# A change to a kernel

A Trainium2 kernel in raw Bass. Each change is traced through the code before it is run; then its result is given, and at the end why.

## The inputs

From the reference program:

~~~python
D_MODEL = 1024
BATCH = 1
SEQ = 256
DEPTH = 2
N_EVEN = (DEPTH + 1) // 2
N_ODD = DEPTH // 2
DIFF_HEADS = 4
DIFF_QK_DIM = 64
DIFF_V_DIM = 2 * DIFF_QK_DIM
ATTN_Q_BLOCK = 128
MOBA_HEADS = 4
MOBA_HEAD_DIM = 128
MOBA_BLOCK = 256
MOBA_TOPK = 3
MOBA_Q_CHUNK = 64
DIFF_QK_W = DIFF_HEADS * 2 * DIFF_QK_DIM
DIFF_V_W = DIFF_HEADS * DIFF_V_DIM
MOBA_W = MOBA_HEADS * MOBA_HEAD_DIM
HY_IN_W = 2 * DIFF_QK_W + DIFF_V_W + 3 * MOBA_W
HY_MIX_W = DIFF_V_W + MOBA_W
GLA_HEADS = 4
GLA_K_W = D_MODEL // 2
GLA_V_W = D_MODEL
GLA_DK = GLA_K_W // GLA_HEADS
GLA_DV = GLA_V_W // GLA_HEADS
GLA_GATE_RANK = 16
GLA_GATE_NORM = 16.0
GLA_CHUNK = 64
GLA_IN_W = 2 * GLA_K_W + 2 * GLA_V_W + GLA_GATE_RANK
D_FF = 4 * D_MODEL
ROPE_THETA = 10000.0
LN_EPS = 1e-5
RMS_EPS = 1e-5
DEEPNORM_ALPHA = (2 * DEPTH) ** 0.25
DEEPNORM_BETA = (8 * DEPTH) ** -0.25
N_MIXERS = 2
N_ATTN_LAYERS = (DEPTH + 1) // 2
N_POOL_LAYERS = DEPTH // 2
GRID_W = 64
EPS = 1e-6
HEAD_DIM = 64
N_KV_HEADS = 4
def setup_inputs(seed=0):
    out = dict(first_inputs(seed))
    for name, value in second_inputs(seed + 1).items():
        if name != "x":
            out[name + "_2"] = value
    return out
def setup_inputs(seed=0):
    import zlib
    import numpy as np
    out = dict(_drawn_inputs(seed))
    spreads = {}
    factors = {'diff_subln': 8.0,
     'gla_b_gate': 8.0,
     'gla_norm': 8.0,
     'attn_norm_2': 3.687,
     'attn_q_gain_2': 8.0,
     'attn_k_gain_2': 7.687,
     'xattn_norm_2': 7.551,
     'mem_norm_2': 5.282,
     'ffn_conv_b_2': 2.941}
    for name, (base, spread) in spreads.items():
        noise = np.random.default_rng([zlib.crc32(name.encode()), seed]).standard_normal(out[name].shape)
        drawn = base * np.exp(spread * noise) if base else spread * noise
        out[name] = jnp.asarray(drawn.astype(out[name].dtype))
    for name, factor in factors.items():
        out[name] = (out[name] * factor).astype(out[name].dtype)
    return out
~~~

## The kernel

This version passes the check below. Parts that the changes do not touch are left out, as marked.

~~~python
from contextlib import ExitStack
import numpy as np
import concourse.bass as bass
from concourse import mybir
from concourse.alu_op_type import AluOpType as ALU
ACT = mybir.ActivationFunctionType
AX = mybir.AxisListType.X
F32 = mybir.dt.float32
F32R = mybir.dt.float32r
BF16 = mybir.dt.bfloat16
U8 = mybir.dt.uint8
P = 128
D = 1024
T = 256
TT = T // P
KT = D // P
# ... lines 17 to 25 left out
SLAB = 2048
RING = 4
LOWS = 6
# ... lines 29 to 31 left out
GLA_COLS = 3088
# ... lines 33 to 60 left out
        self.s0, self.f0, self.r0 = Stage.slabs, Stage.frees, Stage.readies
# ... lines 62 to 70 left out
    st = {}
# ... lines 72 to 96 left out
    for name, stage in st.items():
# ... lines 98 to 118 left out
def build(nc, d):
    st, S = plan()
    out = d["out"]
    with ExitStack() as ctx:
# ... lines 123 to 126 left out
        wh = sb("wh", [P, RING, SLAB], F32R)
        wl = sb("wl", [P, LOWS, SLAB], F32R)
        raw = nc.alloc_sbuf_tensor_at("raw", [P, LOWS, SLAB], F32, offset=nc.sbuf_base - 4 * LOWS * SLAB)
# ... lines 130 to 168 left out
        pall = ctx.enter_context(nc.psum_tensor("ps", [P, 8, CH], F32))
        ps = [pall[:, i, :] for i in range(8)]
        xh, xl = xhl[:, :, 0, :], xhl[:, :, 1, :]
# ... lines 172 to 191 left out
        qk_hi = qk[:, 8:16, :].rearrange("p a b -> p (a b)")
        wup = qk_hi[:, 0:512]
        hlow = qk_hi[:, 1024:1280]
# ... lines 195 to 206 left out
        def bank2(b):
            return ps[b].rearrange("p (a t) -> p a t", t=T)
# ... lines 209 to 216 left out
        def pair(s, n):
            return [v.rearrange("p (k n) -> p k n", n=n) for v in (wh[:, s % RING, :], wl[:, s % LOWS, :])]
        def two(v, s):
            return v.rearrange("p h (n a s) -> p (h n) a s", a=2, s=s)
        raw_loaded = [sem(f"raw_loaded{i}") for i in range(LOWS)]
        wh_ready = sem("wh_ready")
        wl_ready = sem("wl_ready")
        slab_used = sem("slab_used")
        bank_free = sem("bank_free")
        bank_ready = sem("bank_ready")
        tr_done = sem("tr_done")
        xh_done = sem("xh_done")
# ... lines 229 to 242 left out
        pool_order = sem("pool_order")
# ... lines 244 to 295 left out
        gla_small = sem("gla_small")
        z_ready = sem("z_ready")
# ... lines 298 to 340 left out
        def cols(kind, j):
            return {"diff": 2 * j, "moba": 8 + 2 * j, "gqa": 4 * j, "x": 2 * j}[kind]
# ... lines 343 to 368 left out
        def _(sp):
            def load(s):
                if s >= LOWS:
                    sp.wait_ge(slab_used, s - LOWS + 1)
                sp.dma_start(raw[:, s % LOWS, :], d["w_slabs"][s]).then_inc(raw_loaded[s % LOWS], 16)
            H = SLAB // 2
            sp.dma_start(X[:, 0, :], d["x"][0, 0:P, :]).then_inc(x_loaded[0], 16)
            sp.dma_start(raw[:, 0, 0:H], d["w_slabs"][0, :, 0:H]).then_inc(half_loaded[0], 16)
            sp.dma_start(X[:, 1, :], d["x"][0, P:T, :]).then_inc(x_loaded[1], 16)
            sp.dma_start(raw[:, 0, H:SLAB], d["w_slabs"][0, :, H:SLAB]).then_inc(raw_loaded[0], 16)
            sp.dma_start(raw[:, 1, 0:H], d["w_slabs"][1, :, 0:H]).then_inc(half_loaded[1], 16)
            sp.dma_start(raw[:, 1, H:SLAB], d["w_slabs"][1, :, H:SLAB]).then_inc(raw_loaded[1], 16)
# ... lines 381 to 390 left out
        def _(pool):
# ... lines 392 to 398 left out
            def step(ins):
                order[0] += 1
                ins.then_inc(pool_order, 1)
                pool.wait_ge(pool_order, order[0])
# ... lines 403 to 422 left out
            small(subln[:, :], d["diff_subln"].unsqueeze(1))
# ... lines 424 to 439 left out
                sums, dst = rs[:, t, 0:8:2], rstd[:, t, 0:4]
                pool.wait_ge(diff_w, 4 * t + 4)
                step(nc.gpsimd.tensor_tensor(sums, sums, sums, ALU.mult))
                step(nc.gpsimd.tensor_scalar(sums, sums, P * EPS_RMS1, None, ALU.mult))
                pool.wait_ge(var_ready, norm_count("hy_heads", t))
                step(nc.gpsimd.tensor_tensor(dst, var[:, t, 0:4], sums, ALU.add))
                nc.gpsimd.tensor_tensor(dst, dst, mhalf[:, 0:4], ALU.pow).then_inc(rstd_ready, 1)
# ... lines 447 to 456 stand in the diff
            gain("ln_mix_g1", "ln_mix_b1")
            pool.wait_ge(b_copied, TT)
            for lv in range(1, len(LEVELS) + 2):
                s = (LEVELS + [P])[lv - 1]
                b2, e2 = two(ar(GL_B, 4, T), s), two(gE[:, lv % 2], s)
                mid = b2[:, :, 0, s - 1:s].to_broadcast([P, 4 * T // (2 * s), s])
                if lv >= 3:
                    pool.wait_ge(zlev_ready, lv - 2)
                ins = nc.gpsimd.tensor_tensor(e2[:, :, 0, :], mid, b2[:, :, 0, :], ALU.subtract)
                if s < P:
                    ins = nc.gpsimd.tensor_tensor(e2[:, :, 1, :], b2[:, :, 1, :], mid, ALU.subtract)
# ... lines 468 to 480 left out
            for k, (_, t, j) in enumerate(QK_PAIRS):
                p = ar(QK_P, 2, 4, T)[:, k % 2]
                pool.wait_ge(q_sums, k + 1)
                nc.gpsimd.tensor_tensor(p, p, rr[:, t, 4 * j:4 * j + 4].unsqueeze(2).to_broadcast([P, 4, T]), ALU.mult).then_inc(p_norm, 1)
# ... lines 485 to 487 left out
            def divide_x(l):
                for k, (_, t, j) in enumerate(XA_PAIRS):
                    p = ar(XA_P, 2, 2, T)[:, k % 2]
                    pool.wait_ge(x_sums, len(XA_PAIRS) * l + k + 1)
                    nc.gpsimd.tensor_tensor(p, p, rr[:, t, 2 * j:2 * j + 2].unsqueeze(2).to_broadcast([P, 2, T]), ALU.mult).then_inc(x_norm, 1)
# ... lines 493 to 523 left out
        def _(act):
            order = [0]
            def step(ins):
                order[0] += 1
                ins.then_inc(act_order, 1)
                act.wait_ge(act_order, order[0])
            def split(s, i=None, dstep=0):
                if s >= S:
                    return
                act.wait_ge(raw_loaded[s % LOWS], at(i, 16 * dstep // LOWS, 16 * (s // LOWS + 1)))
                if s >= RING:
                    act.wait_ge(slab_used, at(i, dstep, s - RING + 1))
                nc.scalar.activation(wh[:, s % RING, :], raw[:, s % LOWS, :], ACT.Copy).then_inc(wh_ready, 1)
            def prep(name, base=0, ts=range(TT)):
                for t in ts:
                    for half in range(2):
                        act.wait_ge(tr_done, 4 * PREPS.index(name) + 2 * t + half + 1)
                        dst, src = xh[:, 4 * half:4 * half + 4, t * P:(t + 1) * P], bank4(tr_bank(t, half, base, name))
                        if name == "hy_out" and half == 0:
                            act.wait_ge(subln_scaled, 1)
                            nc.scalar.activation(dst, src, ACT.Identity, scale=subln[:, 0:1]).then_inc(xh_done, 1)
                        else:
                            nc.scalar.activation(dst, src, ACT.Copy).then_inc(xh_done, 1)
            def copy_a(stage, k, dst, base=0, scale=1.0, ts=range(TT)):
                s = stage.s0 + k[1]
                for t in ts:
                    if t == 0:
                        act.wait_ge(bank_ready, stage.r0 + k[0] + 1)
                    else:
                        act.wait_ge(slab_used, s + 2)
                    nc.scalar.activation(dst(t), ps[base + 2 * (k[0] % 2) + t][:, :], ACT.Copy, scale=scale).then_inc(bank_free, 1)
            def copy_low(stage, j, dst, bank, scale=1.0):
                act.wait_ge(slab_used, stage.s0 + j + 1)
                nc.scalar.activation(dst, halves(bank)[1], ACT.Copy, scale=scale).then_inc(q_low, 1)
            def copy_b(stage, j, dst, scale=1.0, base=0):
                act.wait_ge(slab_used, stage.s0 + j + 1)
                nc.scalar.activation(dst, bank2(base + j % 4), ACT.Copy, scale=scale).then_inc(bank_free, 1)
# ... lines 561 to 567 left out
            def mem_prep(l):
                for t in range(TT):
                    for half in range(2):
                        act.wait_ge(mem_T, 4 * l + 2 * t + half + 1)
                        nc.scalar.activation(mT[:, 4 * half:4 * half + 4, 0, t * P:(t + 1) * P], bank4(4 + t + 2 * half), ACT.Copy).then_inc(mem_hi, 1)
            def fill_out(gap, k=0):
                i = FILL_GAPS.index(gap) + k
                l, kind, j = FILLS[i]
                act.wait_ge(slab_used, st["fill" + gap].s0 + k + 1)
# ... lines 577 to 579 left out
                nc.scalar.activation(dst, bank2(FILL_BANK[i]), ACT.Copy).then_inc(fill_done, 1)
# ... lines 581 to 583 left out
            def values_out(gap, ts=range(TT)):
                n = "EF".index(gap)
                for t in ts:
                    if t:
                        act.wait_ge(slab_used, st["fill" + gap].s0 + 2)
                    else:
                        act.wait_ge(fill_first, n + 1)
                    nc.scalar.activation(ar(XA_V, TT, D)[:, t, n * CH:(n + 1) * CH], ps[VALUE_GAPS[gap][t]][:, :], ACT.Copy).then_inc(fill_done, 1)
# ... lines 592 to 611 left out
            def softmax(pairs, q0, beside=None, before=None):
                def copy_pT(q):
# ... lines 614 to 620 left out
                    nc.scalar.activation(ar(HY_PT, 2, CH)[:, q % 2, 0:w], ps[ring(kind) + q % 2][:, 0:w], ACT.Copy).then_inc(wT_copied, 1)
# ... lines 622 to 639 left out
            def ffn(name, base):
# ... lines 641 to 643 left out
                def group(g, i=None):
                    up = s0 + 2 * g - 1 if g else s0
                    act.wait_ge(slab_used, at(i, TURN, up + 1))
                    nc.scalar.activation(r[:, g % 2].rearrange("p (a t) -> p a t", t=T), halves(2 * (g % 2))[1], ACT.Copy).then_inc(up_low, 1)
                    act.wait_ge(hid_sq, at(i, TURN // 2, base + g + 1))
                    nc.scalar.activation(hh[:, g % 2, :, :].rearrange("p k t -> p (k t)"), h[:, g % 2, :], ACT.Copy).then_inc(hid_hi, 1)
# ... lines 650 to 664 left out
            def conv(name, l, base, cbase):
# ... lines 666 to 669 left out
                def mid(part, dst, ft, e, i):
                    act.wait_ge(bank_free, at(i, 8, stage.f0 + 4 + e + 1))
# ... lines 672 to 676 left out
                def group(g, i=None):
# ... lines 678 to 681 left out
                    act.wait_ge(slab_used, at(i, 12, up + 1))
                    if g:
                        act.wait_ge(conv_tap, at(i, 16, 2 * (cbase + 2 * g - 1)))
                    nc.scalar.activation(u[:, 0], halves(0)[1], ACT.Copy).then_inc(up_low, 1)
# ... lines 686 to 690 left out
                    act.wait_ge(slab_used, at(i, 12, up + 2))
                    if g:
                        act.wait_ge(conv_tap, at(i, 16, 2 * (cbase + 2 * g)))
                    nc.scalar.activation(u[:, 1], halves(2)[1], ACT.Copy).then_inc(up_low, 1)
                    mid(1, cv[:, g % 2], FT2 + 2 * g, 2 * g + 1, i)
                    split(up + 1 + LOOKAHEAD, i, 12)
                    if g == CV_GROUPS - 1:
                        act.wait_ge(tail_sq, l + 1)
                        nc.scalar.activation(hh[:, g % 2, 0, :], h[:, g % 2, 0:T], ACT.Copy).then_inc(tail_hi, 1)
                        act.wait_ge(hid_sq, base + g + 1)
                        nc.scalar.activation(hh[:, g % 2, 1, :], h[:, g % 2, T:2 * T], ACT.Copy).then_inc(hid_hi, 1)
                    else:
                        act.wait_ge(hid_sq, at(i, 4, base + g + 1))
                        nc.scalar.activation(hh[:, g % 2, :, :].rearrange("p k t -> p (k t)"), h[:, g % 2, :], ACT.Copy).then_inc(hid_hi, 1)
# ... lines 705 to 716 left out
            def half_split(s, h):
                part = slice(h * SLAB // 2, (h + 1) * SLAB // 2)
                act.wait_ge(raw_loaded[s] if h else half_loaded[s], 16)
                nc.scalar.activation(wh[:, s, part], raw[:, s, part], ACT.Copy).then_inc(wh_ready if h else half_hi, 1)
# ... lines 721 to 740 left out
            nc.scalar.activation(cw[:, :, :, :].rearrange("p l a j -> p (l a j)"), ps[7][:, 0:16 * FT2], ACT.Copy).then_inc(cw_done, 1)
# ... lines 742 to 749 left out
            def block_heads(heads):
                act.wait_ge(moba_sums, 1)
                act.wait_ge(pv_done, Q_HY + 6)
                for h in heads:
                    ins = nc.scalar.activation(xn[:, 0, CH + h * P:CH + (h + 1) * P], ps[out_bank("moba", 0, 0)][:, h * P:(h + 1) * P], ACT.Copy,
# ... lines 755 to 770 left out
            fill_out("A")
            ffn("ffn0", 0)
            ln_squares(0)
            prep("gla", ts=(0,))
            splits(st["ffn0"], 2 * SQ_GROUPS - 1, 2 * SQ_GROUPS)
            prep("gla", ts=(1,))
            fill_out("B")
            splits(st["fillB"], 0, 1)
# ... lines 779 to 785 stand in the diff
            qk_copy(0)
            for t in range(TT):
                act.wait_ge(z_ready, t + 1)
                step(nc.scalar.activation(gTmp[:, t, :], ps[4 + t][:, :], ACT.Abs))
                step(nc.scalar.activation(gTmp[:, t, :], gTmp[:, t, :], ACT.Exp, scale=-1.0))
                nc.scalar.activation(gTmp[:, t, :], gTmp[:, t, :], ACT.Ln, bias=1.0).then_inc(ln_done, 1)
            for j in (1, 2):
                qk_copy(j)
            act.wait_ge(kv_stored, 16 * 2)
            for t in range(TT):
                act.wait_ge(b_ready, t + 1)
                nc.scalar.activation(ar(GL_B, 4, T)[:, :, t * P:(t + 1) * P], bank4(6 + t), ACT.Copy).then_inc(b_copied, 1)
# ... lines 798 to 814 left out
            for t in range(TT):
                rv = ar(A_NAT, TT, 2048)[:, t, D:2 * D]
                act.wait_ge(bank_free, g.f0 + 4 + 5 + 8)
                nc.scalar.activation(rv, rv, ACT.Silu).then_inc(r_act, 1)
                if t == 0:
                    act.wait_ge(lv_ready, 17)
                    nc.scalar.activation(ar(GL_A01, 4, P), bank4(4), ACT.Copy).then_inc(a01_done, 1)
# ... lines 822 to 842 left out
            def mem_values(c):
                g = st["kv1"]
                for t in range(TT):
                    if t:
                        act.wait_ge(slab_used, g.s0 + 4 + 2 * c)
# ... lines 848 to 863 left out
            for c, (h0, nh) in enumerate(QK_HEADS):
                splits(g, 2 * c, 2 * c + 2)
                copy_a(g, (c, 2 * c), lambda t: nat[:, t, QKV_COLS[c]:QKV_COLS[c] + CH], base=4)
                for t in range(TT):
                    e = 2 * c + t
                    act.wait_ge(bank_free, g.f0 + 4 + e + 1)
# ... lines 870 to 888 left out
            def copy_first(k):
# ... lines 890 to 892 left out
                nc.scalar.activation(gqa_pT(k)[:, 0:CH], ps[4][:, :], ACT.Copy).then_inc(q_first, 1)
# ... lines 894 to 912 left out
            for l in range(2):
# ... lines 914 to 919 left out
                def queries(j):
                    act.wait_ge(slab_used, g.s0 + j + 1)
                    nc.scalar.activation(q_hi[:, 2 * j:2 * j + 2, :], halves(2 * j)[0], ACT.Copy, scale=SCALE["x"]).then_inc(q_low, 1)
                def key_hi(j):
# ... lines 924 to 927 left out
                    else:
                        act.wait_ge(bank_free, st["kv1"].f0 + j - 1)
                    nc.scalar.activation(k_hi[:, 2 * j:2 * j + 2, :], k_piece(l, j), ACT.Copy).then_inc(k_high, 1)
                def value_hi(t):
# ... lines 932 to 935 left out
                    nc.scalar.activation(v_hi[:, t, :], ar(XA_V, TT, D)[:, t, :], ACT.Copy).then_inc(v_high, 1)
                def probs_hi(k):
# ... lines 938 to 940 left out
                    nc.scalar.activation(p_hi[:, k % 2, :], ps[2 + k % 2][:, :], ACT.Copy).then_inc(p_high, 1)
# ... lines 942 to 952 left out
                def heads_hi(h):
                    act.wait_ge(tr_done, 4 * PREPS.index(f"xo{l}") + h + 1)
                    nc.scalar.activation(xh[:, 2 * h:2 * h + 2, :], bank2(4 + h), ACT.Copy).then_inc(xh_done, 1)
# ... lines 956 to 993 left out
                if l == 0:
# ... lines 995 to 999 left out
                    for b in range(4):
                        act.wait_ge(pmix_ready, b + 1)
                        nc.scalar.activation(mix[:, 2 * b:2 * b + 2, :], bank2(4 + b), ACT.Copy).then_inc(pmix_done, 1)
# ... lines 1003 to 1014 left out
            act.wait_ge(x_ready, x_count("conv1"))
            nc.scalar.activation(xn[:, 1, CH:D], X[:, 1, CH:D], ACT.Square, scale=D ** -0.5, accum_out=var[:, 1, 1:2]).then_inc(var_ready, 1)
        @block.vector
        def _(dve):
            order = [0]
            def step(ins):
                order[0] += 1
# ... lines 1022 to 1031 stand in the diff
                for j in range(a, b):
                    split(stage.s0 + j + LOOKAHEAD)
            def prep(name, base=0, ts=range(TT)):
                for t in ts:
                    for half in range(2):
                        dve.wait_ge(xh_done, 4 * PREPS.index(name) + 2 * t + half + 1)
                        part = slice(4 * half, 4 * half + 4), slice(t * P, (t + 1) * P)
                        dst, src, hi = xl[:, part[0], part[1]], bank4(tr_bank(t, half, base, name)), xh[:, part[0], part[1]].bitcast(F32)
                        if name == "hy_out" and half == 0:
                            nc.vector.scalar_tensor_tensor(dst, src, subln[:, 0:1], hi, ALU.mult, ALU.subtract).then_inc(bank_free, 1)
                        else:
                            nc.vector.tensor_tensor(dst, src, hi, ALU.subtract).then_inc(bank_free, 1)
# ... lines 1044 to 1060 left out
            def mem_prep(l):
                for t in range(TT):
                    for half in range(2):
                        dve.wait_ge(mem_hi, 4 * l + 2 * t + half + 1)
                        part = slice(4 * half, 4 * half + 4), slice(t * P, (t + 1) * P)
                        nc.vector.tensor_tensor(mT[:, part[0], 1, part[1]], bank4(4 + t + 2 * half), mT[:, part[0], 0, part[1]].bitcast(F32),
                                                ALU.subtract).then_inc(mem_lo, 1)
            def ln_part(c, t, wait_ct, base=0):
                cs = slice(c * CH, (c + 1) * CH)
# ... lines 1070 to 1122 left out
            def wait_a(stage):
                def w(c, t):
                    if t == 0:
                        dve.wait_ge(bank_ready, stage.r0 + c + 1)
                    else:
                        dve.wait_ge(slab_used, stage.s0 + 2 * c + 2)
                return w
            def wait_x(stage):
                def w(c, t):
                    if t == 0:
                        dve.wait_ge(bank_ready, stage.r0 + c + 1)
                    else:
                        dve.wait_ge(slab_used, stage.s0 + 3 + c)
                return w
            def wait_ffn(s_end, f):
                def w(c, t):
                    if t == 0:
                        dve.wait_ge(ff_first, f + 1)
                    else:
                        dve.wait_ge(slab_used, s_end)
# ... lines 1143 to 1230 left out
            def ffn(name, base, lbase):
# ... lines 1232 to 1234 left out
                def group(g, i=None):
# ... lines 1236 to 1238 left out
                    dve.wait_ge(bank_free, at(i, TURN // 2, stage.f0 + 4 + g + 1))
                    nc.vector.scalar_tensor_tensor(h[:, g % 2, :], r[:, g % 2, :], 0.0, r[:, g % 2, :], ALU.max, ALU.mult).then_inc(hid_sq, 1)
                    dve.wait_ge(hid_hi, at(i, TURN // 2, base + g + 1))
                    nc.vector.tensor_tensor(hl[:, g % 2, :, :].rearrange("p k t -> p (k t)"), h[:, g % 2, :],
                                            hh[:, g % 2, :, :].rearrange("p k t -> p (k t)").bitcast(F32), ALU.subtract).then_inc(hid_lo, 1)
# ... lines 1244 to 1258 left out
            def conv(name, l, base, cbase, lbase):
# ... lines 1260 to 1277 left out
                def last_half(a, g):
# ... lines 1279 to 1284 left out
                    else:
                        ins.then_inc(conv_tap, 1)
                        dve.wait_ge(tail_hi, l + 1)
                        nc.vector.tensor_tensor(hl[:, g % 2, 0, :], h[:, g % 2, 0:T], hh[:, g % 2, 0, :].bitcast(F32), ALU.subtract).then_inc(tail_lo, 1)
# ... lines 1289 to 1298 left out
                def last_group():
# ... lines 1300 to 1310 left out
                    nc.vector.tensor_tensor(hl[:, g % 2, 1, :], h[:, g % 2, T:2 * T], hh[:, g % 2, 1, :].bitcast(F32), ALU.subtract).then_inc(hid_lo, 1)
                    split(up + 1 + LOOKAHEAD)
                def group(g, i=None):
# ... lines 1314 to 1328 left out
                    nc.vector.tensor_tensor(hl[:, g % 2, :, :].rearrange("p k t -> p (k t)"), h[:, g % 2, :],
                                            hh[:, g % 2, :, :].rearrange("p k t -> p (k t)").bitcast(F32), ALU.subtract).then_inc(hid_lo, 1)
# ... lines 1331 to 1341 left out
            def half_split(s, h):
                part = slice(h * SLAB // 2, (h + 1) * SLAB // 2)
                dve.wait_ge(wh_ready if h else half_hi, s + 1)
                nc.vector.tensor_tensor(wl[:, s, part], raw[:, s, part], wh[:, s, part].bitcast(F32), ALU.subtract).then_inc(wl_ready if h else half_lo, 1)
# ... lines 1346 to 1378 left out
            dve.wait_ge(bank_free, g.f0 + 4 + 4)
# ... lines 1380 to 1384 left out
            dve.wait_ge(bank_free, g.f0 + 4 + 8)
# ... lines 1386 to 1407 left out
            def diff_out(t):
                dve.wait_ge(rstd_ready, norm_count("hy_heads", t))
                dst = xn[:, t, 0:CH].rearrange("p (h w) -> p h w", w=P)
                nc.vector.tensor_tensor(dst, bank4(out_bank("diff", t, 0)), rstd[:, t, 0:4].unsqueeze(2).to_broadcast([P, 4, P]), ALU.mult).then_inc(xn_ready, 1)
# ... lines 1412 to 1441 left out
            for t in range(TT):
                dve.wait_ge(ln_done, t + 1)
                nc.vector.scalar_tensor_tensor(gg[:, t, :], ps[4 + t][:, :], 0.0, gTmp[:, t, :], ALU.min, ALU.subtract).then_inc(g_ready, 1)
# ... lines 1445 to 1472 left out
            for t in range(TT):
                rv = ar(A_NAT, TT, 2048)[:, t, D:2 * D].rearrange("p (h w) -> p h w", w=T)
                dve.wait_ge(r_act, t + 1)
                nc.vector.tensor_tensor(rv, rv, glag[:, :].unsqueeze(1).to_broadcast([P, 4, T]), ALU.mult).then_inc(sr_done, 1)
# ... lines 1477 to 1549 left out
            for c in (1, 2):
# ... lines 1551 to 1554 left out
                for t in range(TT):
                    dve.wait_ge(bank_free, g.f0 + 4 + 2 * c + t + 1)
# ... lines 1557 to 1608 left out
            for l in range(2):
# ... lines 1610 to 1613 left out
                def queries(j):
                    high, rest = q_hi[:, 2 * j:2 * j + 2, :].bitcast(F32), qk[:, 8 + 2 * j:10 + 2 * j, :]
# ... lines 1616 to 1620 left out
                def key_lo(j):
                    dve.wait_ge(k_high, 4 * l + j + 1)
                    nc.vector.tensor_tensor(k_low(l, j), k_piece(l, j), k_hi[:, 2 * j:2 * j + 2, :].bitcast(F32), ALU.subtract).then_inc(k_split, 1)
                def value_lo(t):
                    dve.wait_ge(v_high, 2 * l + t + 1)
                    nc.vector.tensor_tensor(v_lo[:, t, :], ar(XA_V, TT, D)[:, t, :], v_hi[:, t, :].bitcast(F32), ALU.subtract).then_inc(v_split, 1)
                def most_x(k):
                    _, t, j = XA_PAIRS[k]
                    dve.wait_ge(scores_ready, Q_XA[l] + k + 1)
                    nc.vector.tensor_reduce(nb[:, t, 2 * j:2 * j + 2], bank2(k % 2), AX, ALU.max, negate=True).then_inc(nb_ready, 1)
# ... lines 1631 to 1634 left out
                def probs_lo(k):
                    dve.wait_ge(p_high, 4 * l + k + 1)
                    nc.vector.tensor_tensor(p_lo[:, k % 2, :], ps[2 + k % 2][:, :], p_hi[:, k % 2, :].bitcast(F32), ALU.subtract).then_inc(x_copied, 1)
                def low_x(h):
                    dve.wait_ge(xh_done, 4 * PREPS.index(f"xo{l}") + h + 1)
                    rows = slice(2 * h, 2 * h + 2)
                    nc.vector.tensor_tensor(xl[:, rows, :], bank2(4 + h), xh[:, rows, :].bitcast(F32), ALU.subtract).then_inc(bank_free, 1)
# ... lines 1642 to 1723 left out
        def _(pe):
            def slab(s, i=None, step=0):
                pe.wait_ge(wl_ready, at(i, step, s + 1))
# ... lines 1727 to 1739 left out
            def chunk_a(stage, c, j, free=None, base=0, between=None, late=None, x=(xh, xl)):
                for half in range(2):
# ... lines 1742 to 1747 left out
                    for t, ks in ((0, (0, 1)), (1, (0, 1)), (0, (2, 3)), (1, (2, 3))) if s < 2 else [(t, range(4)) for t in range(TT)]:
                        if s < 2 and (t, ks[0]) == (0, 2):
                            slab(s)
                        if half == 0:
                            pe.wait_ge(bank_free, (stage.f0 if free is None else free) + 2 * c + t + 1)
                        if free is None and c == 0:
                            pe.wait_ge(bank_free, stage.f0 + (4 if half else 2 * t + 1))
# ... lines 1755 to 1765 left out
                    ins.then_inc(slab_used, 1)
                    if between:
                        between(half)
            def project_heads(stage, in_first, in_last=None):
                for t in range(TT):
                    ts = slice(t * P, (t + 1) * P)
                    for half in range(2):
                        for c in range(2):
# ... lines 1774 to 1779 left out
                            for k in range(4):
                                kt = 4 * half + k
                                if t == 0 and c == 0 and k % 2 == 0:
                                    pe.wait_ge(bank_free, stage.f0 + kt // 2 + 1)
# ... lines 1784 to 1786 left out
                            if t:
                                ins.then_inc(slab_used, 1)
# ... lines 1789 to 1792 left out
            def project_out(stage, src, w, v, between=None, first=True):
                if first:
                    prep(src, w, v, ts=(0,))
                for t in range(TT):
                    ts = slice(t * P, (t + 1) * P)
                    for c in range(2):
                        for half in range(2):
# ... lines 1800 to 1805 left out
                            if c == 0:
                                pe.wait_ge(bank_free, stage.f0 + 2 * t + half + 1)
# ... lines 1808 to 1814 left out
                            if t == 1:
                                ins.then_inc(slab_used, 1)
# ... lines 1817 to 1826 left out
            def keys(s, bank, mid=None, late=None, late_at=KT // 2):
                slab(s)
                wa, wb = pair(s, T)
                for a in range(2):
# ... lines 1831 to 1833 left out
                    for kt in range(KT):
# ... lines 1835 to 1838 left out
                        ins = nc.tensor.matmul(o, wb[:, kt, cs], mT[:, kt, 0, :], start=False, stop=(kt == KT - 1))
                ins.then_inc(slab_used, 1)
            def fill(gap, k=0, mid=None, late=None, late_at=KT // 2):
# ... lines 1842 to 1848 left out
                slab(s)
                wa, wb = pair(s, CH)
                for t in range(TT):
                    if t and mid:
                        mid()
                    o, ts = ps[VALUE_GAPS[gap][t]][:, :], slice(t * P, (t + 1) * P)
                    for n in range(4):
# ... lines 1856 to 1860 left out
                        ins = nc.tensor.matmul(o, mT[:, kt, 1, ts], wa[:, n, :], start=False, stop=(kt == KT - 1))
                    if k and t == 0:
                        ins.then_inc(fill_first, 1)
                ins.then_inc(slab_used, 1)
            def slab_up(s, bank, tiles=(0, 1), i=None, step=0, stage=None):
                slab(s, i, step)
                wa, wb = pair(s, T)
                if stage:
                    pe.wait_ge(bank_free, stage.f0 + 2)
                for a in tiles:
                    o = bank2(bank)[:, a, :]
                    cs = slice(a * P, (a + 1) * P)
                    for kt in range(KT):
                        if stage and a == tiles[0] and kt % 4 == 0:
                            pe.wait_ge(xh_done, 4 * stage.prep + 3 + kt // 4)
                        nc.tensor.matmul(o, wa[:, kt, cs], xh[:, kt, :], start=(kt == 0), stop=False)
                        nc.tensor.matmul(o, wb[:, kt, cs], xh[:, kt, :], start=False, stop=False)
                    for kt in range(KT):
                        if stage and a == tiles[0] and kt % 4 == 0:
# ... lines 1880 to 1885 stand in the diff
                if stage:
                    pe.wait_ge(bank_free, stage.f0 + 2)
                for a in range(2):
                    if stage and a:
                        pe.wait_ge(bank_free, stage.f0 + 3)
                    for kt in range(KT):
                        if stage and a == 0 and kt % 4 == 0:
                            pe.wait_ge(xh_done, 4 * stage.prep + 3 + kt // 4)
                        nc.tensor.matmul(ps[bank + a][:, 0:T], wb[:, kt, a * P:(a + 1) * P], xh[:, kt, :], start=(kt == 0), stop=False,
                                         skip_group_check=True)
                for a in range(2):
                    for kt in range(KT):
                        if stage and a == 0 and kt % 4 == 0:
                            pe.wait_ge(bank_free, stage.f0 + 3 + kt // 4)
                        ins = nc.tensor.matmul(ps[bank + a], wa[:, kt, a * P:(a + 1) * P], xhl[:, kt, :, :], start=False, stop=(kt == KT - 1),
                                               skip_group_check=True)
                ins.then_inc(slab_used, 1)
# ... lines 1903 to 1905 left out
            def down_part(s, par, t, c, last=False, ks=range(2)):
                wa, wb = pair(s, D)
                o = ps[4 + 2 * c + t][:, :]
                ts, cs = slice(t * P, (t + 1) * P), slice(c * CH, (c + 1) * CH)
# ... lines 1910 to 1914 left out
            def slab_down(s, par, i=None, step=0):
                slab(s, i, step)
# ... lines 1917 to 1919 left out
                ins.then_inc(slab_used, 1)
            def ffn(name, base, fills):
                stage = st[name]
                s0 = stage.s0
                def up(g, i=None):
                    if g:
                        pe.wait_ge(bank_free, at(i, TURN // 2, stage.f0 + g + 3))
# ... lines 1927 to 1953 left out
                down_part(s, g % 2, 1, 1).then_inc(slab_used, 1)
                down_part(s + 1, (g + 1) % 2, 1, 0, last=True).then_inc(ff_half, 1)
                down_part(s + 1, (g + 1) % 2, 1, 1, last=True).then_inc(slab_used, 1)
            def conv(name, base):
                stage = st[name]
                s0 = stage.s0
                def up(g, i=None):
                    s = s0 + 3 * g - 1 if g else s0
                    for a in range(2):
                        pe.wait_ge(bank_free, at(i, 8, stage.f0 + 2 * g + a + 3 if g else stage.f0 + 2 + 2 * a))
# ... lines 1964 to 1967 left out
                def last_down_slab():
# ... lines 1969 to 1980 left out
                    down_part(s, par, 1, 1, True).then_inc(slab_used, 1)
# ... lines 1982 to 1998 left out
                def up_by_token():
                    open_up(0, 2)
                    pe.wait_ge(wh_ready, s0 + 2)
                    pe.wait_ge(bank_free, stage.f0 + 2)
# ... lines 2003 to 2013 left out
                    pe.wait_ge(xh_done, 4 * stage.prep + 4)
                    for e in range(2):
                        tile_low(e, 1)
                        pe.wait_ge(bank_free, stage.f0 + 4)
                        for a in range(2):
                            ins = tile_high(e, a, 1)
                        ins.then_inc(slab_used, 1)
# ... lines 2021 to 2087 left out
            def values(q, kind, t, j, v):
# ... lines 2089 to 2093 left out
                if kind == "moba":
                    pe.wait_ge(bank_free, st["hy_in"].f0 + 4 + 12)
# ... lines 2096 to 2118 left out
            def values_q(k, v):
# ... lines 2120 to 2122 left out
                if t:
                    pe.wait_ge(bank_free, st["wo"].f0 + 1 + j // 2)
# ... lines 2125 to 2171 left out
            def first_scores(half):
                if half == 0:
                    hy_blocks(range(4, 8))
                    pe.wait_ge(bank_free, st["hy_in"].f0 + 4 + 10)
# ... lines 2176 to 2182 left out
            pe.wait_ge(bank_free, st["hy_in"].f0 + 4 + 8)
# ... lines 2184 to 2186 left out
            blocks_done(0, HY_FILLS)
            def first_tile():
                pe.wait_ge(moba_free, 1)
                prep(xn, xn_ready, xn_at("hy_heads"), ts=(0,), pairs="hy_out")
            attention(HY_PAIRS, Q_HY, nat, scored=3, transposed=2, before_last=first_tile)
            project_out(st["hy_out"], xn, xn_ready, xn_at("hy_heads"), first=False)
            fill("A", mid=lambda: prep(X, x_ready, x_at("mix0"), ts=(0,)), late=lambda: prep(X, x_ready, x_at("mix0"), ts=(1,)))
            ffn("ffn0", 0, 1)
# ... lines 2195 to 2207 stand in the diff
            for t in range(TT):
                pe.wait_ge(g_ready, t + 1)
                for h in range(4):
                    ins = nc.tensor.matmul(bank4(6 + t)[:, h, :], ar(GL_G, TT, CH)[:, t, h * P:(h + 1) * P], tri, start=True, stop=True)
                ins.then_inc(b_ready, 1)
            pe.wait_ge(bank_free, g.f0 + 7)
            slab_wide(g.s0 + 4, 2)
            def level(lv):
# ... lines 2216 to 2218 left out
                if lv == 0:
                    pe.wait_ge(bank_free, g.f0 + 9)
# ... lines 2221 to 2223 left out
                for t in range(1 if lv == 8 else TT):
                    ts = slice(t * P, (t + 1) * P)
# ... lines 2226 to 2236 left out
            pe.wait_ge(bank_free, g.f0 + 8)
            for c in range(4):
                chunk_a(g, c, 5 + 2 * c, free=g.f0 + 5, between=(lambda half: level(6 + half)) if c == 3 else None)
# ... lines 2240 to 2245 left out
            pe.wait_ge(bank_free, g.f0 + 4 + 5 + 8)
            pe.wait_ge(lv_done, 16)
            for t in range(TT):
                if t == 1:
                    pe.wait_ge(a01_done, 1)
                for h in range(4):
                    o = bank2(t + 2 * (h // 2))[:, h % 2, :]
# ... lines 2253 to 2272 left out
            pe.wait_ge(bank_free, st["qkv"].f0 + 4 + 4)
# ... lines 2274 to 2306 left out
            def last_pairs(at):
# ... lines 2308 to 2316 left out
                if at == (1, 0, 1):
                    pe.wait_ge(bank_free, st["wo"].f0 + 4)
                    mem_prep(1)
            project_out(st["wo"], None, None, None, last_pairs, first=False)
            for l in range(2):
# ... lines 2322 to 2325 left out
                def scores_x(j):
                    for h in (2 * j, 2 * j + 1):
                        pe.wait_ge(bank_free, g.f0 + 4 + h + 1)
# ... lines 2329 to 2346 left out
                def values_x(j):
                    pe.wait_ge(v_split, TT * l + TT)
                    pe.wait_ge(x_copied, len(XA_PAIRS) * l + 2 * j + 2)
                    if j == 0:
                        pe.wait_ge(bank_free, g.f0 + 4 + 3)
# ... lines 2352 to 2380 left out
                if l == 0:
# ... lines 2382 to 2395 left out
                    pe.wait_ge(bank_free, st["kv1"].f0 + 2)
# ... lines 2397 to 2412 left out
def constants():
# ... lines 2414 to 2429 left out
    def tiles(a):
# ... lines 2431 to 2435 left out
    table = np.concatenate([np.asarray(p, dtype=f) for p in parts], 1)
    j, q = i[:, None], i[None, :]
    levels = [j == q] + [(j // (2 * s) == q // (2 * s)) & (j % (2 * s) < s) & (q % (2 * s) >= s) for s in LEVELS]
    levels = np.concatenate(levels, 1).astype(f)
    pool = np.zeros((T, 4, T), f)
# ... lines 2441 to 2445 left out
    return {"c_table": np.ascontiguousarray(table), "c_levels": np.ascontiguousarray(levels), "c_pool": pool.reshape(T, 4 * T)}
def slabs(a):
    def cols(w, n0):
        return [w[:, n0:n0 + T].reshape(KT, P, T)]
    def chunk(w, n0):
        return [w[k:k + 4 * P, n0:n0 + CH].reshape(4, P, CH) for k in (0, 4 * P)]
    def rows(w, g):
        return [w[g * T:(g + 1) * T].reshape(2, P, D)]
    def ffn(w1, w2):
        out = cols(w1, 0)
        for g in range(1, SQ_GROUPS):
            out += cols(w1, g * T) + rows(w2, g - 1)
        return out + rows(w2, SQ_GROUPS - 1)
    def conv(w1, w2):
        out = cols(w1, 0) + cols(w1, D_FF2)
        for g in range(1, CV_GROUPS):
            out += cols(w1, g * T) + cols(w1, D_FF2 + g * T) + rows(w2, g - 1)
        return out + rows(w2, CV_GROUPS - 1)
    def fills(gap):
        got = []
        for i, g in enumerate(FILL_GAPS):
            if g == gap:
                l, kind, j = FILLS[i]
                if kind == "k":
                    got += cols(a["xattn_w_kv"][l], j * T)
                elif j % 2 == 0:
                    got += chunk(a["xattn_w_kv"][l], D + j * T)
        return got
    paired = a["attn_w_o"].reshape(2, 2, 4, 64, D).transpose(0, 2, 1, 3, 4).reshape(D, D)
    out = []
    for n0 in (0, 512, 1536, 2048, 1024, 2560):
        out += chunk(a["hy_w_in"], n0)
    for c in range(2):
        out += chunk(a["hy_w_out"], c * CH)
# ... lines 2480 to 2486 stand in the diff
        out += chunk(a["gla_w_in"], D + c * CH)
    out += fills("C")
    for c in range(2):
        out += chunk(a["gla_w_out"], c * CH)
    out += fills("D")
    out += ffn(a["ffn_w1"][1], a["ffn_w2"][1])
    out += fills("E")
# ... lines 2494 to 2499 left out
    for l in range(2):
        if l:
            for j in range(2, 4):
                out += cols(a["xattn_w_kv"][l], j * T)
            for c in range(2):
                out += chunk(a["xattn_w_kv"][l], D + c * CH)
        for j in range(4):
            out += cols(a["xattn_w_q"][l], j * T)
        out += [w for pair in zip(chunk(a["xattn_w_o"][l], 0), chunk(a["xattn_w_o"][l], CH)) for w in pair]
# ... lines 2509 to 2511 left out
    return np.stack([w.transpose(1, 0, 2).reshape(P, SLAB) for w in out])
def kernel(**inputs):
    import concourse.bacc as bacc
    from concourse.bass_utils import run_bass_kernel_spmd
    a = {k: np.asarray(v) for k, v in inputs.items()}
    arrays = {"x": a["x"], "hy_w_in": a["hy_w_in"][0], "diff_lambda": a["diff_lambda"][0], "diff_subln": a["diff_subln"][0],
              "hy_w_out": a["hy_w_out"][0], "gla_w_in": a["gla_w_in"][0], "gla_w_gate_up": a["gla_w_gate_up"][0],
              "gla_b_gate": a["gla_b_gate"][0], "gla_norm": a["gla_norm"][0], "gla_w_out": a["gla_w_out"][0],
# ... lines 2520 to 2543 left out
~~~

## The check

Each version is built for the chip and then run in the instruction-level simulator with its race detector on. The run must end, and the outputs must be finite and agree with the reference within bounds. A version can fail by a data race, a semaphore race, a deadlock, NaN or inf, wrong values, a read of memory that it has not written, or a refusal by the build. The simulator fills memory that was never written with NaN and refuses most reads of bytes that still belong to an earlier tile.

## Change 1, to the kernel above

~~~diff
--- before.py
+++ after.py
@@ -447,10 +447,13 @@
             norm("ln_mix0", 1, 1.0, EPS_LN, ln=True)
             pool.wait_ge(x_ready, x_count("mix0"))
             gain("ln_ffn_g0", "ln_ffn_b0")
-            nc.gpsimd.memset(hlow[0:64, :], 1.0)
+            for r in (0, 64):
+                step(nc.gpsimd.memset(hlow[r + 32:r + 64, :], 1.0))
             step(nc.gpsimd.memset(wup, 0.0))
-            nc.gpsimd.dma_start(qk_hi[112:128, 0:512], d["gla_w_gate_up"]).then_inc(gla_small, 16)
-            nc.gpsimd.dma_start(wup[0:1, :], d["gla_b_gate"].unsqueeze(0)).then_inc(gla_small, 16)
+            for r in (0, 64):
+                for a in range(2):
+                    nc.gpsimd.dma_start(wup[r + 16 * a:r + 16 * a + 16, :], d["gla_w_gate_up"]).then_inc(gla_small, 16)
+                nc.gpsimd.dma_start(wup[r + 32:r + 33, :], d["gla_b_gate"].unsqueeze(0)).then_inc(gla_small, 16)
             norm("ln_ffn0", 1, 1.0 / D, EPS_LN)
             pool.wait_ge(x_ready, x_count("ffn0"))
             nc.gpsimd.memset(arena[:, GL_ATT:GL_ATT + 1024], 0.0).then_inc(pool_init, 1)
@@ -779,7 +782,9 @@
             g = st["gla"]
             splits(g, 0, 1)
             act.wait_ge(slab_used, g.s0 + 1)
-            nc.scalar.activation(hlow[64:P, :], bank2(2)[64:P, 1, :], ACT.Copy).then_inc(bank_free, 1)
+            for r in (0, 64):
+                ins = nc.scalar.activation(hlow[r:r + 32, :], bank2(2)[r:r + 32, 1, :], ACT.Copy)
+            ins.then_inc(bank_free, 1)
             def qk_copy(j):
                 splits(g, 1 + j, 2 + j)
                 copy_low(g, 1 + j, qk[:, 2 * j:2 * j + 2, :], 2 * (j % 2), P ** -0.5 if j < 2 else 1.0)
@@ -1022,10 +1027,17 @@
                 ins.then_inc(dve_order, 1)
             def sync():
                 dve.wait_ge(dve_order, order[0])
+            def gate_low(s):
+                high, whole = [v.rearrange("p (k n) -> p k n", n=T)[:, :, 0:P].rearrange("p k (a r) -> p k a r", a=2)
+                               for v in (wh[:, s % RING, :], raw[:, s % LOWS, :])]
+                nc.vector.tensor_tensor(high[:, :, :, 16:32], whole[:, :, :, 16:32], high[:, :, :, 0:16].bitcast(F32), ALU.subtract).then_inc(wl_ready, 1)
             def split(s, i=None, dstep=0):
                 if s >= S:
                     return
                 dve.wait_ge(wh_ready, at(i, dstep, s + 1))
+                if s == st["gla"].s0:
+                    gate_low(s)
+                    return
                 nc.vector.tensor_tensor(wl[:, s % LOWS, :], raw[:, s % LOWS, :], wh[:, s % RING, :].bitcast(F32), ALU.subtract)\
                     .then_inc(wl_ready, 1)
             def splits(stage, a, b):
@@ -1880,6 +1892,19 @@
                             pe.wait_ge(bank_free, stage.f0 + 3 + kt // 4)
                         ins = nc.tensor.matmul(o, wa[:, kt, cs], xl[:, kt, :], start=False, stop=(kt == KT - 1))
                 ins.then_inc(slab_used, 1)
+            def gate_slab(stage, o):
+                slab(stage.s0)
+                w = pair(stage.s0, T)[0]
+                pe.wait_ge(bank_free, stage.f0 + 2)
+                for kt in range(KT):
+                    if kt % 4 == 0:
+                        pe.wait_ge(xh_done, 4 * stage.prep + 3 + kt // 4)
+                    nc.tensor.matmul(o, w[:, kt, 0:P], xh[:, kt, :], start=(kt == 0), stop=False)
+                for kt in range(KT):
+                    if kt % 4 == 0:
+                        pe.wait_ge(bank_free, stage.f0 + 3 + kt // 4)
+                    ins = nc.tensor.matmul(o, w[:, kt, 0:P], xl[:, kt, :], start=False, stop=(kt == KT - 1))
+                ins.then_inc(slab_used, 1)
             def slab_wide(s, bank, i=None, step=0, stage=None):
                 slab(s, i, step)
                 wa, wb = pair(s, T)
@@ -2195,13 +2220,14 @@
             pe.wait_ge(mean_ready, 1)
             fill("B", mid=lambda: prep(X, x_ready, x_at("ffn0"), ts=(0,)), late=lambda: prep(X, x_ready, x_at("ffn0"), ts=(1,)), late_at=6)
             g = st["gla"]
-            slab_up(g.s0, 2, tiles=(1,), stage=g)
+            gate_slab(g, bank2(2)[:, 1, :])
             slab_wide(g.s0 + 1, 0)
-            pe.wait_ge(gla_small, 32)
+            pe.wait_ge(gla_small, 96)
             pe.wait_ge(bank_free, g.f0 + 5)
             pe.wait_ge(fill_done, 2)
             for t in range(TT):
-                nc.tensor.matmul(ps[4 + t][:, :], hlow[:, t * P:(t + 1) * P], wup, start=True, stop=True).then_inc(z_ready, 1)
+                rows = slice(64 * t, 64 * t + 64)
+                nc.tensor.matmul(ps[4 + t][:, :], hlow[rows, t * P:(t + 1) * P], wup[rows, :], start=True, stop=True).then_inc(z_ready, 1)
             slab_wide(g.s0 + 2, 2)
             pe.wait_ge(bank_free, g.f0 + 6)
             slab_wide(g.s0 + 3, 0)
@@ -2480,7 +2506,7 @@
     out += fills("A")
     out += ffn(a["ffn_w1"][0], a["ffn_w2"][0])
     out += fills("B")
-    out += cols(a["gla_w_in"], GLA_COLS - T)
+    out += cols(np.tile(a["gla_w_in"][:, GLA_COLS - 16:], (1, T // 16)), 0)
     for j in range(4):
         out += cols(a["gla_w_in"], j * T)
     for c in range(4):
~~~

### Trace

1. Hunks in order.
   - Pool: `hlow` memset moves from rows 0:64 to rows 32:64 and 96:128. `wup` gets four `gla_w_gate_up` copies and two bias rows, so six DMAs on `gla_small`.
   - ACT: the gate copy becomes two 32-row activations with one `bank_free` increment.
   - DVE: `gate_low` writes into `wh` for slab `st["gla"].s0`; the `wl` subtraction is skipped there.
   - PE: new `gate_slab`; it replaces `slab_up(..., tiles=(1,))`.
   - PE: `gla_small` threshold 32 becomes 96; the z matmuls contract 64 rows each, at rows 0 and 64.
   - Host: the gate slab becomes the last 16 columns tiled 16 times.

2. Host slab. `GLA_COLS - 16` is 3072, so the slice is [1024, 16] and the tile gives [1024, 256]. `cols(..., 0)` reshapes it to (8, 128, 256), the shape the old call gave. Slab count and numbering are unchanged. In the slab, column n of every kt holds gate weight n mod 16.

3. `gate_low` values. The view takes columns 0:128 of each kt and splits them into a=2, r=64. Output columns are 64a+16..64a+31; operands are raw columns 64a+16..+31 and `wh` columns 64a+0..+15. Raw column 16+i equals raw column i because of the period 16. The result is therefore raw minus rounded high for weight i: the exact low part, rounded into F32R. For kt=0, a=0, the write covers columns 16..31 and the read 0..15. For kt=7, a=1, it writes 1872..1887 (7*256+64+16) and reads 1856..1871. Read and written `wh` columns are disjoint. Each operand has three free dims, [8, 2, 16], matching the three-pattern tensor_tensor layout if the partition is counted apart; both SBUF inputs start at partition 0, so the quadrant hazard does not arise.

4. Could anyone read or write `wh` unordered around this in-place write? ACT wrote the slot with `then_inc(wh_ready, 1)`; DVE waits `wh_ready` at s+1 before `gate_low`. PE reads after `slab(stage.s0)`, which waits `wl_ready` at s+1, and `gate_low` carries exactly that increment. ACT reuses the slot at s+4 after `slab_used` reaches s+1, which the last gate matmul supplies. Ordered throughout.

5. `raw` starts at `nc.sbuf_base - 4 * LOWS * SLAB`, right after `wl` was allocated, so it appears to alias `wl`. Skipping the `wl` write leaves raw values in that slot. Does anything read it as a low part? `gate_slab` takes `pair(...)[0]` only. The next load of the slot, slab s+6, waits `slab_used` at s+1, which lies behind PE, which lies behind DVE. No stale low part is used.

6. Does the Python test `s == st["gla"].s0` see the right slab if `split` runs in a dynamic loop? ffn0 has 1+2*15+1 = 32 slabs. ACT's `splits(st["ffn0"], 31, 32)`, `splits(st["fillB"], 0, 1)` and then `splits(g, 0, 1)` put gla.s0 at ffn0.s0+33, if fillB has one slab. A lookahead of 2 places it at j=31, an explicit split outside the groups; 3 would place it at j=30. `LOOKAHEAD` and the loop bounds are left out. Slabs 0 and 1 alone have half splits in the printed lines. Nothing printed puts this slab in a loop body.

7. `gate_slab`. Sixteen matmuls write bank 2, second half; `start` only at kt=0 of the first pass, `stop` at kt=7 of the second. Waits: `bank_free` f0+2, then `xh_done` 4*prep+3 and +4, then `bank_free` f0+3 and f0+4. These match the old path for its first tile, and it increments `slab_used` once, as before. Output rows 64a..+15 are high times (xh+xl), and rows 64a+16..+31 are low times (xh+xl). That contains all three old products plus the tiny low-low one.

8. ACT copies. r=0 copies PSUM rows 0:32 to `hlow` rows 0:32, r=64 rows 64:96. Only the second carries `bank_free`. Can the increment precede the first copy's completion? The Trainium skill's TensorE page calls the ScalarE queue strict FIFO, and its PSUM page says an engine-attached update fires on instruction completion; the second copy cannot overtake the first in that queue. The count remains one, so f0+5 is still the gate for PE. The loop name `r` is now local to the ACT function, while nested `ffn` uses `r[:, g % 2]`; the line that binds that `r` is left out, and a local arena view in `ffn` would shield it.

9. Pool initialisation. The two `hlow` memsets cover 32 partitions at 32 and 96, each stepped; `wup` is then zeroed with another step. `step` counts through `order[0]`, so the extra waits meet their own increments. ACT's rows 0:32 and 64:96 are disjoint from the memset rows. DMAs then fill rows 0:16, 16:32, 64:80, 80:96 and single rows 32 and 96: all disjoint, all after the zeroing has completed.

10. Does 96 mean every DMA has landed? Six DMAs times 16 is 96, the full total, so no partial mix can satisfy it. The issue comes after Pool's waits, so the wait covers the ones as well. `hlow` rows are fully written: 0:32 ACT, 32:64 ones, likewise 64:128. No unwritten `wup` row exists.

11. The z matmul, t=0: rows 0:64. Product = high·up + low·up + 1·bias + ones times zero rows 33:64. The sum equals the old h·up plus bias. `hlow` for r=64 covers all 256 tokens, so its 128:256 slice is valid.

12. Row-tile hazard: t=0 uses row tile 0 and t=1 row tile 64, and such matmuls may run concurrently. The Trainium skill's PSUM page forbids different row tiles in one bank at once; here the outputs are `ps[4]` and `ps[5]`, different banks. Starts 0 and 64 are permitted tile positions. Each has its own `z_ready` increment, and ACT waits t+1 per bank. The neighbouring slab_wide calls use banks 0/1 and 2/3.

13. Weighing. The riskiest new access is the in-place DVE write to `wh`, closed by `wl_ready` before PE and `slab_used` before reuse. Residual doubt sits in the left-out binding of `r`, the lookahead, and the builder's taste for the three-free-dim operand. The printed lines give no fault, so a passing run is expected.

Verdict before the run: it passes the check (chance of passing: 86 in 100).

### Result

The version passed the check.

## Why change 1 passed

A near version failed with a data race:

~~~text
RaceCondition: Serialization hazard (Pool instruction with Q7 core 0 writing SBUF partitions 32-47 then Pool instruction with Q7 core 2 writing SBUF partitions 32-47): the earlier instruction is Pool instruction #48 and engine Pool is only synchronized with Pool instructions through #45 when the current instruction issues; two Q7 cores both reading, or both writing, the same 16 SBUF partitions at the same time can corrupt data and hang the Pool engine (seen on trn2 hardware). Make the Pool engine wait for the earlier instruction's completion before it issues the current one.
Earlier instruction:
[cut]
~~~

From that version to this one:

~~~diff
--- before.py
+++ after.py
@@ -449,5 +449,5 @@
             gain("ln_ffn_g0", "ln_ffn_b0")
             for r in (0, 64):
-                nc.gpsimd.memset(hlow[r + 32:r + 64, :], 1.0)
+                step(nc.gpsimd.memset(hlow[r + 32:r + 64, :], 1.0))
             step(nc.gpsimd.memset(wup, 0.0))
             for r in (0, 64):
~~~

The rule comes from the message: two Q7 cores writing the same 16 partitions need the earlier Pool instruction finished before the later one issues. The GPSIMD skill page adds that consecutive Pool instructions are no barrier between cores.

The easiest place to break was the fill order in the Pool hunk. Cores count from the operand's start partition. `hlow[r + 32:r + 64, :]` at r=0 starts at 32, so core 0 writes 32-47. `nc.gpsimd.memset(wup, 0.0)` starts at 0, so core 2 writes 32-47. At r=64, core 0 writes 96-111, where `wup` uses core 6. The bytes differ; the partitions do not.

`step(...)` around each `hlow` memset increments `pool_order` and waits before the next issue. Without it, the near version was refused for core 0 then core 2 on 32-47, with #48 outside the synchronisation through #45. The message as shown is cut before any source line; among the printed Pool lines only the r=0 memset puts core 0 on 32-47, so #48 is that memset, and the later one, with core 2 there, is `wup`.

The older `hlow[0:64, :]` memset was unstepped too, but started at 0 like `wup`, so the same core owned each group.

The simulator's pass shows nothing about the chip.

The trace in hindsight. Step 9 decided it only in part: it noted that the `hlow` memsets are "each stepped" and that `wup` is then zeroed, but tested byte coverage and semaphore counts. It never counted Q7 cores from start partition 32 or 96, so the risk that the near version met was closed without being named. Step 6 rested on the left-out `LOOKAHEAD` and loop bounds, and step 8 on the left-out binding of `r`. The pass settles, for this build and simulator, the doubts over those two and over the three-free-dim operand.

To carry over. When a Pool memset moves to a different start partition, recount which Q7 core owns each 16-partition group against the neighbouring Pool instructions, even where the bytes are disjoint, and look for a completion wait between them.
